# A change to a kernel

A Trainium2 kernel in Tile for eight cores. Each change is traced through the code before it is run; then its result is given, and at the end why.

## The inputs

From the reference program:

~~~python
D_MODEL = 1024
BATCH = 1
SEQ = 1024
DEPTH = 1
FOX_HEADS = 8
FOX_HEAD_DIM = 64
FOX_WIDTH = FOX_HEADS * FOX_HEAD_DIM
Q_BLOCK = 128
RWKV_HEADS = 8
RWKV_HEAD_DIM = 64
RWKV_WIDTH = RWKV_HEADS * RWKV_HEAD_DIM
DECAY_LORA = 64
AAA_LORA = 64
GATE_LORA = 128
LN_X_EPS = 64e-5
N_BRANCHES = 2
SHIFT_WIDTH = 3 * RWKV_WIDTH + DECAY_LORA + AAA_LORA + GATE_LORA
IN_SPLITS = [FOX_WIDTH, 2 * FOX_WIDTH, 3 * FOX_WIDTH, 3 * FOX_WIDTH + FOX_HEADS,
             3 * FOX_WIDTH + FOX_HEADS + SHIFT_WIDTH]
D_IN = 3 * FOX_WIDTH + FOX_HEADS + SHIFT_WIDTH + N_BRANCHES * D_MODEL
RWKV_SPLITS = [RWKV_WIDTH, 2 * RWKV_WIDTH, 3 * RWKV_WIDTH, 3 * RWKV_WIDTH + DECAY_LORA,
               3 * RWKV_WIDTH + DECAY_LORA + AAA_LORA]
N_GROUPS = 4
EXPERTS_PER_GROUP = 8
N_EXPERTS = N_GROUPS * EXPERTS_PER_GROUP
TOP_K = 2
D_EXPERT = 512
MOE_BLOCK = 128
NORM_EPS = 1e-6
kernel_name = 'fox_rwkv7_hmoe_adaln_block'
~~~

The reference program's inputs, by name, type and shape, before any split over the cores:

~~~text
x: bfloat16 [1, 1024, 1024]
c: bfloat16 [1, 1024]
ada_w: bfloat16 [1, 1024, 6144]
ada_b: bfloat16 [1, 6144]
norm1_g: bfloat16 [1, 1024]
w_in: bfloat16 [1, 1024, 5384]
fox_forget_b: bfloat16 [1, 8]
shift_mu: bfloat16 [1, 1792]
rwkv_w0: bfloat16 [1, 512]
rwkv_w2: bfloat16 [1, 64, 512]
rwkv_a0: bfloat16 [1, 512]
rwkv_a2: bfloat16 [1, 64, 512]
rwkv_g2: bfloat16 [1, 128, 512]
rwkv_k_k: bfloat16 [1, 512]
rwkv_k_a: bfloat16 [1, 512]
rwkv_r_k: bfloat16 [1, 8, 64]
ln_x_g: bfloat16 [1, 512]
ln_x_b: bfloat16 [1, 512]
w_out_fox: bfloat16 [1, 512, 1024]
w_out_rwkv: bfloat16 [1, 512, 1024]
w_o: bfloat16 [1, 1024, 1024]
norm2_g: bfloat16 [1, 1024]
router_group_w: bfloat16 [1, 1024, 4]
router_group_b: bfloat16 [1, 4]
router_expert_w: bfloat16 [1, 1024, 32]
router_expert_b: bfloat16 [1, 32]
exp_w1: bfloat16 [1, 32, 1024, 512]
exp_w3: bfloat16 [1, 32, 1024, 512]
exp_w2: bfloat16 [1, 32, 512, 1024]
final_g: bfloat16 [1024]
~~~

## The kernel

This version passes the check below. Parts that the changes do not touch are left out, as marked.

~~~python
import ml_dtypes
import numpy as np
from concourse import mybir, bass
from concourse.libnrt import TRN2_NUM_CORES_PER_NODE, PhysicalAddress, logical_to_physical_core_id
from concourse.replica_groups import get_dma_mask_from_physical
F32 = mybir.dt.float32
BF = mybir.dt.bfloat16
F16 = mybir.dt.float16
I32 = mybir.dt.int32
U32 = mybir.dt.uint32
A = mybir.ActivationFunctionType
O = mybir.AluOpType
AX = mybir.AxisListType
RG = [list(range(8))]
AXES = ("core_a", "core_b", "hbm")
DBG = False
DBG_NAMES = []
def input_shard_spec():
    return {
        "fox_forget_b": (None, AXES),
        "rwkv_w0": (None, AXES),
        "rwkv_a0": (None, AXES),
# ... lines 23 to 28 left out
        "rwkv_a2": (None, None, AXES),
        "rwkv_g2": (None, None, AXES),
        "exp_w1": (None, AXES, None, None),
        "exp_w3": (None, AXES, None, None),
        "exp_w2": (None, AXES, None, None),
    }
_SZ = {F32: 4, BF: 2, F16: 2, I32: 4, U32: 4}
class Arena:
    def __init__(self, pool, lo, hi):
        self.pool, self.lo, self.hi, self.cur, self.top = pool, lo, hi, lo, lo
    def t(self, shape, dt, name):
        n = _SZ[dt]
        for s in shape[1:]:
            n *= s
        n = (n + 31) // 32 * 32
        off = self.cur
        self.cur += n
        self.top = max(self.top, self.cur)
        assert self.cur <= self.hi, (name, self.cur, self.hi)
        return self.pool.tile(list(shape), dt, name=name, offset=off)
    def reset(self, to=None):
        self.cur = self.lo if to is None else to
def _consts():
    i = np.arange(128)
    s, t = i[:, None], i[None, :]
    parts = {}
    parts["mstrict"] = (s < t)
    parts["mincl"] = (s <= t)
    for k in range(7):
        d = 1 << k
        parts["lm%d" % k] = (s // (2 * d) == t // (2 * d)) & ((s // d) % 2 == 1) & ((t // d) % 2 == 0)
    parts["causal"] = np.where(t <= s, 0.0, -1e30)
    parts["iota"] = np.broadcast_to(t, (128, 128))
    names = list(parts)
    return names, np.concatenate([np.asarray(parts[n], np.float32) for n in names], axis=1).astype(ml_dtypes.bfloat16)
def kernel(tc, ins, outs):
    nc = tc.nc
    pid = nc.partition_id()
    V, S, G, T = nc.vector, nc.scalar, nc.gpsimd, nc.tensor
    cnames, carr = _consts()
    ctab = nc.inline_tensor(carr)
    idtab = nc.inline_tensor(np.eye(128, dtype=np.float32))
    notfirst = nc.inline_tensor(np.array([[0.0]] + [[1.0]] * 7, np.float32))
    tokid = np.zeros((128, 17), np.float32)
    tokid[:, 0:16:2] = np.arange(8)[None, :] * 128
    tokid[:, 1:16:2] = np.arange(128)[:, None] + 1
    tokid[:, 16] = 1024 + np.arange(128)
    ttab = nc.inline_tensor(tokid)
    H2d = nc.dram_tensor("h2_all", [1024, 1024], BF)
    modd = nc.dram_tensor("mod_rows", [48, 128], F32)
    Yd = [nc.dram_tensor("y_mine%d" % h, [1152, 512], BF) for h in range(2)]
    def dump(name, tile_ap, shape):
        if DBG:
            d = nc.dram_tensor("dbg_" + name, list(shape), tile_ap.dtype)
            DBG_NAMES.append("dbg_" + name)
            idx = tuple(slice(None) for _ in shape)
            nc.sync.dma_start(out=d[idx], in_=tile_ap)
    w_in = ins["w_in"][0]
    wk = w_in.rearrange("(k p) c -> p k c", p=128)
    K = 1024
    with tc.sbuf_pool(name="sb", bufs=1) as pool, tc.psum_pool(name="psp", bufs=8) as pp:
        P = Arena(pool, 0, 54 * K + 512)
        EX = Arena(pool, 111 * K, 207 * K)
        Gr = Arena(pool, 54 * K + 512, 86 * K + 512)
        R1 = Arena(pool, 86 * K + 512, 135 * K)
        R2 = Arena(pool, 135 * K, 207 * K + 512)
        LGa = Arena(pool, 135 * K, 143 * K)
        FX = Arena(pool, 143 * K, 155 * K)
        FX2 = FX
        R2.cur = 155 * K
        def ps(shape, dt=F32, name="ps", tag="ps"):
            return pp.tile(list(shape), dt, name=name, tag=tag, bufs={"ps": 4, "fx": 3, "gt": 1}[tag])
        ET = mybir.EngineType
        cT = P.t([128, 8], BF, "cT")
        nc.sync.dma_start(out=cT[:], in_=ins["c"][0].rearrange("(k p) -> p k", p=128))
        ident = P.t([128, 128], F32, "ident")
        nc.scalar.dma_start(out=ident[:], in_=idtab[:, :])
        adaw = ins["ada_w"][0].rearrange("(k p) c -> p k c", p=128)
        adaA = Gr.t([128, 8, 2, 128], BF, "adaA")
        for j, m in enumerate((1, 0)):
            nc.sync.dma_start(out=adaA[:, :, m, :], in_=adaw[:, :, bass.ds(pid * 128 + m * 1024, 128)])
        adab = P.t([128, 6], BF, "adab")
        nc.scalar.dma_start(out=adab[:], in_=ins["ada_b"][0].rearrange("(m r p) -> p r m", p=128, r=8)[:, bass.ds(pid, 1), :])
        n1g = P.t([128, 8], BF, "n1g")
        nc.scalar.dma_start(out=n1g[:], in_=ins["norm1_g"][0].rearrange("(k p) -> p k", p=128))
        Wraw = R1.t([128, 8, 642], BF, "Wraw")
        for c0, sl in ((64, bass.ds(pid * 64 + 2056, 64)), (0, bass.ds(pid * 64 + 1544, 64))):
            nc.sync.dma_start(out=Wraw[:, :, c0:c0 + 64], in_=wk[:, :, sl])
        xst = [Gr.t([128, 1024], BF, "xst%d" % i) for i in range(8)]
        xin = ins["x"][0]
        def load_x(i):
            nc.sync.dma_start(out=xst[i][:], in_=xin[i * 128:(i + 1) * 128, :])
        load_x(0)
        adaB = Gr.t([128, 8, 4, 128], BF, "adaB")
        prm = P.t([16, 128], BF, "prm")
        V.memset(prm[:], 0.0)
        nf = P.t([128, 1], F32, "nf")
        cst = P.t([128, carr.shape[1]], BF, "cst")
        C = {n: cst[:, i * 128:(i + 1) * 128] for i, n in enumerate(cnames)}
# ... lines 128 to 134 left out
        rbias = P.t([128, 36], BF, "rbias")
        tid = P.t([128, 17], F32, "tid")
        mu = ins["shift_mu"]
        rows = [mu[0:1, bass.ds(pid * 64, 64)], mu[0:1, bass.ds(pid * 64 + 512, 64)], mu[0:1, bass.ds(pid * 64 + 1024, 64)],
                ins["rwkv_w0"][0:1, :], ins["rwkv_a0"][0:1, :], ins["rwkv_k_k"][0:1, :], ins["rwkv_k_a"][0:1, :],
                ins["rwkv_r_k"][0, 0:1, :]]
        for i, r in enumerate(rows):
            nc.gpsimd.dma_start(out=prm[i:i + 1, 0:64], in_=r)
        nc.gpsimd.dma_start(out=prm[8:10, :], in_=mu[0:1, 1536:1792].rearrange("o (a b) -> (o a) b", a=2))
        nc.gpsimd.dma_start(out=nf[:], in_=notfirst[bass.ds(pid, 1), 0:1].to_broadcast([128, 1]))
        def small_loads():
            for i in range(1, 8):
                load_x(i)
            nc.sync.dma_start(out=Wraw[:, :, 128:192], in_=wk[:, :, bass.ds(pid * 64 + 2568, 64)])
            nc.sync.dma_start(out=Wraw[:, :, 386:642], in_=wk[:, :, 3080:3336])
            nc.sync.dma_start(out=cst[:], in_=ctab[:, :])
            for c0, sl in ((320, bass.ds(pid * 64 + 1024, 64)), (192, bass.ds(pid * 64, 64)), (256, bass.ds(pid * 64 + 512, 64))):
                nc.sync.dma_start(out=Wraw[:, :, c0:c0 + 64], in_=wk[:, :, sl])
            nc.sync.dma_start(out=Wraw[:, :, 384:385], in_=wk[:, :, bass.ds(pid + 1536, 1)])
            nc.sync.dma_start(out=w2s[0:64, :], in_=ins["rwkv_w2"][0])
            nc.sync.dma_start(out=w2s[64:128, :], in_=ins["rwkv_a2"][0])
            for m in range(4):
                nc.sync.dma_start(out=adaB[:, :, m, :], in_=adaw[:, :, bass.ds(pid * 128 + (m + 2) * 1024, 128)])
            nc.sync.dma_start(out=n2g[:], in_=ins["norm2_g"][0].rearrange("(k p) -> p k", p=128))
            nc.sync.dma_start(out=fb[:], in_=ins["fox_forget_b"][0:1, :].to_broadcast([128, 1]))
            nc.sync.dma_start(out=g2s[:], in_=ins["rwkv_g2"][0])
            nc.sync.dma_start(out=lgr[:], in_=ins["ln_x_g"][0:1, :].to_broadcast([128, 64]))
            nc.sync.dma_start(out=lbr[:], in_=ins["ln_x_b"][0:1, :].to_broadcast([128, 64]))
            nc.sync.dma_start(out=rw[:, :, 0:4], in_=ins["router_group_w"][0].rearrange("(k p) c -> p k c", p=128))
            nc.sync.dma_start(out=rw[:, :, 4:36], in_=ins["router_expert_w"][0].rearrange("(k p) c -> p k c", p=128))
            nc.sync.dma_start(out=rbias[:, 0:4], in_=ins["router_group_b"][0:1, :].to_broadcast([128, 4]))
            nc.sync.dma_start(out=rbias[:, 4:36], in_=ins["router_expert_b"][0:1, :].to_broadcast([128, 32]))
            nc.sync.dma_start(out=tid[:], in_=ttab[:, :])
        identb = P.t([128, 128], BF, "identb")
        identh = P.t([128, 128], F16, "identh")
        mhalf = P.t([128, 8], F32, "mhalf")
        V.memset(mhalf[:], -0.5)
        ones = P.t([128, 128], F32, "ones")
        V.memset(ones[:], 1.0)
        xt_off = R1.cur
        xTp = R1.t([128, 64 + 8192], BF, "xTp")
        V.memset(xTp[:, 0:64], 0.0)
# ... lines 177 to 183 left out
        WW = [Whi, Wlo]
        vw_off = R1.cur
        VW = R1.t([128, 8, 2, 65], BF, "VW")
        rsh = R1.t([128, 512], F32, "rsh")
        junk = FX.t([128, 1024], BF, "junk")
        FX.reset()
        def bcast(dst, col, terms, n):
            for c in range(n):
                for q in range(terms):
                    T.matmul(dst(c), col(c, q), identb[:], start=q == 0, stop=q == terms - 1)
        def split(dst, src, tmp):
            n = dst.shape[2]
            V.tensor_copy(dst[:, :, 0], src)
            for q in range(1, n):
                V.tensor_tensor(tmp, src if q == 1 else tmp, dst[:, :, q - 1], O.subtract)
                V.tensor_copy(dst[:, :, q], tmp)
        def proj_hj(j, hook=None):
            o = ps([128, 512], name="pj")
            for k in range(8):
                if k == 4 and hook:
                    hook()
                for q in range(2):
                    for h in range(2):
                        T.matmul(o[64 * h:64 * h + 64, :], WW[q][:, k, 64 * j:64 * j + 64], xT[:, k, h * 512:(h + 1) * 512],
                                 start=k == 0 and q == 0, stop=k == 7 and q == 1)
            return o
        pb_off = R2.cur
        tmpA = [R2.t([128, 512], F32, "tmpA%d" % i) for i in range(2)]
        qt = [R2.t([128, 520], F32, "qt%d" % i) for i in range(2)]
        tmpB = R2.t([128, 512], F32, "tmpB")
        rkv = [R2.t([128, 512], F32, "rkv%d" % j) for j in range(3)]
        rr, kx, vv = rkv
        kk_off = R2.cur
        qk = R2.t([128, 1024], F32, "qk")
        kk = R2.t([128, 512], F32, "kk")
        def mix_a(j, o, m):
            q, t = qt[j % 2], tmpA[j % 2]
            V.tensor_tensor(q[:, 1:513], o[:], rsh[:], O.mult)
            V.tensor_copy(q[0:64, 0:1], nbias[0:64, j:j + 1])
            V.tensor_copy(q[64:128, 0:1], q[0:64, 512:513])
            S.activation(t[:], q[:, 0:512], A.Identity, scale=pc[m], bias=bias[:, j:j + 1])
        def mix_b(j, om):
            V.scalar_tensor_tensor(rkv[j][:], qt[j % 2][:, 1:513], pc[om], tmpA[j % 2][:], O.mult, O.add)
        def tok_sum(dst, src, tag="fx"):
            pst = [ps([128, 4], name="pst%d" % h, tag=tag) for h in range(2)]
            for c in range(4):
                for h in range(2):
                    T.matmul(pst[h][:, c:c + 1], src[64 * h:64 * h + 64, c * 128:(c + 1) * 128], ones[64 * h:64 * h + 64, 0:1], start=True, stop=True)
            for h in range(2):
                V.tensor_copy(dst[:, 4 * h:4 * h + 4], pst[h][:])
# ... lines 234 to 236 left out
        def modpart(w, lo, n, nm, gated=()):
# ... lines 238 to 241 left out
            mine = P.t([128, n], F32, "mine" + nm)
            V.tensor_reduce(mine[:], pm[:, 0:n, :], AX.X, O.add)
            V.tensor_tensor(mine[:], mine[:], adab[:, lo:lo + n], O.add)
            for g in gated:
# ... lines 246 to 252 left out
        mincl = P.t([128, 128], F32, "mincl")
        H2 = [slice(0, 64), slice(64, 128)]
        FL = []
        def fill(n=1):
            for _ in range(n):
                if FL:
                    FL.pop(0)()
        man = tc.manual_schedule(engines={ET.PE, ET.DVE, ET.Activation, ET.Pool})
        man.__enter__()
        if True:
            csf = P.t([128, 8], F32, "csf")
# ... lines 264 to 288 left out
            def xload(i):
                tp = ps([128, 8, 128], BF, "tp")
                for k in range(8):
                    T.transpose(tp[:, k, :], xst[i][:, k * 128:(k + 1) * 128], identb[:])
                V.tensor_copy(xT[:, :, i * 128:(i + 1) * 128], tp[:])
                S.activation(junk[:], xst[i][:], A.Square, accum_out=ss[:, i:i + 1])
# ... lines 295 to 302 left out
            for k in range(8):
                if k in (0, 3, 6):
                    S.activation(Whi[:, k, 0:128], Wraw[:, k, 0:128], A.Identity, scale=gs1[:, k:k + 1])
                else:
                    G.tensor_scalar(Whi[:, k, 0:128], Wraw[:, k, 0:128], gs1[:, k:k + 1], None, O.mult)
                V.scalar_tensor_tensor(Wlo[:, k, 0:128], Wraw[:, k, 0:128], gs1[:, k:k + 1], Whi[:, k, 0:128], O.mult, O.subtract)
                if k % 2 == 1:
                    xload(4 + k // 2)
            def scale_w(hi, lo, c0, c1, eng):
                n = c1 - c0
                f = qk[:, 0:8 * n].rearrange("p (k c) -> p k c", k=8)
                G.tensor_tensor(f, Wraw[:, :, c0:c1], gs1[:].unsqueeze(2).to_broadcast([128, 8, n]), O.mult)
                if eng is S:
                    S.copy(hi, f)
                else:
                    G.tensor_copy(hi, f)
                G.tensor_tensor(lo, f, hi, O.subtract)
# ... lines 320 to 334 left out
            split(rsq, rstd[:], tm8[:])
            V.tensor_reduce(bias[:], pb[:], AX.X, O.add)
            nbias = P.t([128, 4], F32, "nbias")
            V.tensor_scalar(nbias[:], bias[:], -1.0, None, O.mult)
# ... lines 339 to 341 left out
            for h in range(2):
                pr = ps([128, 4, 128], name="pr", tag="fx")
                bcast(lambda c: pr[:, c, :], lambda c, q: rsq[:, 4 * h + c, q:q + 1].to_broadcast([128, 128]), 3, 4)
                S.copy(rsb[:, h * 512:(h + 1) * 512], pr[:].rearrange("p c t -> p (c t)"))
                prs.append(pr)
# ... lines 347 to 349 left out
            yo = FX2.t([128, 8, 129], F32, "yo")
            hts_off = P.cur
            hTs = P.t([128, 2, 8, 129], BF, "hTs")
            for k in range(8):
# ... lines 354 to 364 left out
            def pst_mm():
                for h in range(2):
                    pst.append(ps([128, 4], name="pst%d" % h, tag="fx"))
                for c in range(4):
                    for h in range(2):
                        T.matmul(pst[h][:, c:c + 1], tmpB[H2[h], c * 128:(c + 1) * 128], ones[H2[h], 0:1], start=True, stop=True)
            xl = FX2.t([128, 2, 128], F32, "xl")
            LM = [P.t([128, 2, 128], BF, "LM%d" % j) for j in range(2)]
            def lora_mix(j, n):
                V.tensor_scalar(xl[:, j, :], plw[:, j, 0:128], pc[n], None, O.mult)
                V.tensor_scalar(xl[:, j, 0:1], xl[:, j, 0:1], nf[:], None, O.mult)
                V.scalar_tensor_tensor(xl[:, j, :], plw[:, j, 1:129], pc["1" + n], xl[:, j, :], O.mult, O.add)
            def lora_hi(j):
                S.copy(LM[j][:, 0, :], xl[:, j, :])
            def lora_lo(j):
                V.tensor_tensor(LM[j][:, 1, :], xl[:, j, :], LM[j][:, 0, :], O.subtract)
# ... lines 381 to 394 left out
            LG = [LGa.t([128, 8, 2, 128], BF, "LG%d" % j) for j in range(2)]
# ... lines 396 to 421 left out
            VH = P.t([128, 8, 2, 64], BF, "VH")
            def vproj_mm(lo, n):
                pv = ps([128, 3, 2, 65], name="pv", tag="fx")
                for i in range(n):
                    for k in range(8):
                        T.matmul(pv[:, i], xT[:, k, (lo + i) * 128:(lo + i + 1) * 128], VW[:, k], start=k == 0, stop=k == 7)
                return pv
            vlo = pool.tile([128, 8, 65], F32, name="vlo", offset=R1.lo + 47328)
            def vproj_ev(lo, n, pv):
                S.copy(vf[:, lo:lo + n, :], pv[:, 0:n, 0, :])
                S.copy(vlo[:, lo:lo + n, :], pv[:, 0:n, 1, :])
            def vproj_end():
                G.tensor_tensor(vf[:], vf[:], vlo[:], O.add)
                G.tensor_tensor(vf[:], vf[:], rstd[:].unsqueeze(2).to_broadcast([128, 8, 65]), O.mult)
                G.tensor_tensor(vf[:], vf[:], vbb[:].unsqueeze(1).to_broadcast([128, 8, 65]), O.add)
                G.tensor_copy(z, vf[:, :, 64])
            pv0 = vproj_mm(0, 3)
            def lora2(lhs, pr):
                o = ps([128, 512], name="l2")
                for q in range(2):
                    for h in range(2):
                        T.matmul(o[64 * h:64 * h + 64, :], lhs, LG[0][pr, 4 * h:4 * h + 4, q, :], start=q == 0, stop=q == 1)
                return o
# ... lines 445 to 456 left out
            EH = float(np.exp(-0.5)) * 0.5
# ... lines 458 to 463 left out
            AR = R2.t([128, 4, 2, 128], F32, "AR")
# ... lines 465 to 480 left out
            def elementwise(c2):
                hs = slice(c2 * 256, c2 * 256 + 256)
                c4 = slice(2 * c2, 2 * c2 + 2)
                V.scalar_tensor_tensor(bt[:, hs], bt[:, hs], 0.5, iP[:, hs], O.mult, O.mult)
                V.scalar_tensor_tensor(AR[:, c4, 0, 1:128], v4(kk)[:, c4, 1:128], -1.0, v4(Pp)[:, c4, 0:127], O.mult, O.mult)
                V.tensor_scalar(AR[:, c4, 0, 0], v4(kk)[:, c4, 0], -1.0, None, O.mult)
                V.tensor_tensor(AR[:, c4, 1, :], v4(rr)[:, c4], v4(Pp)[:, c4], O.mult)
                V.tensor_tensor(kt[:, hs], kx[:, hs], iP[:, hs], O.mult)
# ... lines 489 to 504 left out
                        def u(h=h, k0=k0):
                            if k0 == 0:
                                st[h] = ps([128, 512], name="pqkj", tag="gt")
                            for k in (k0, k0 + 1):
                                for q in range(2):
                                    T.matmul(st[h][:], WW[q][:, k, 192:320], xT[:, k, h * 512:(h + 1) * 512], start=k == 0 and q == 0, stop=k == 7 and q == 1)
                            if k0 == 6:
                                V.tensor_tensor(qk[:, h * 512:(h + 1) * 512], st[h][:], rsb[:, h * 512:(h + 1) * 512], O.mult)
# ... lines 513 to 516 left out
            def load_gate(g4):
                Gr.cur = Gr.lo + 8 * K * (g4 % 2)
                w = Gr.t([128, 8, 512], BF, "wgt%d" % g4)
                if g4 < 2:
                    V.tensor_copy(w[:, 0, 0:1], LG[0][:, 0, 0, 0:1])
                nc.sync.dma_start(out=w[:], in_=wk[:, :, 3336 + 512 * g4:3848 + 512 * g4])
                wgt.append(w)
# ... lines 524 to 532 left out
            TM = [TMa[:, c] for c in range(8)]
# ... lines 534 to 537 left out
            RHS = [R1.t([128, 4, 128], F32, "RHS%d" % h) for h in range(2)]
# ... lines 539 to 548 left out
            QA = P.t([128, 1024], BF, "QA")
            KA = P.t([128, 1024], BF, "KA")
            KB = P.t([64, 1024], BF, "KB")
            tot = P.t([128, 8], F32, "tot")
            pre = P.t([128, 8], F32, "pre")
            def u_cum():
                pcu = ps([128, 2, 8], name="pcu", tag="fx")
                T.matmul(pcu[:, 0, :], mincl[:], lf, start=True, stop=True)
                T.matmul(pcu[:, 1, :], ones[:], lf, start=True, stop=True)
                V.memset(tot[:], 0.0)
                V.tensor_copy(tot[:, 1:8], pcu[:, 1, 0:7])
                V.tensor_tensor_scan(pre[:], ones[:, 0:8], tot[:], 0.0, O.mult, O.add)
                V.tensor_tensor(cum[:], pcu[:, 0, :], pre[:], O.add)
                V.tensor_scalar(cum[:], cum[:], -8.0, None, O.mult)
                split(cuq, cum[:], tm8[:])
            def u_ncb(h):
                pr = ps([128, 4, 128], name="prc", tag="fx")
                bcast(lambda c: pr[:, c, :], lambda c, q: cuq[:, 4 * h + c, q:q + 1].to_broadcast([128, 128]), 3, 4)
                S.copy(ncb[:, h * 512:(h + 1) * 512], pr[:].rearrange("p c t -> p (c t)"))
                G.tensor_tensor(ncd[:, 4 * h:4 * h + 4, :], ncb[:, h * 512:(h + 1) * 512].rearrange("p (c t) -> p c t", c=4), C["causal"].unsqueeze(1).to_broadcast([128, 4, 128]), O.add)
            def u_qka():
                G.tensor_scalar(qk[:], qk[:], bias[:, 3:4], None, O.add)
                G.tensor_copy(QA[0:64, :], qk[0:64, :])
                G.tensor_copy(KA[64:128, :], qk[64:128, :])
                G.tensor_tensor(QA[64:128, :], qk[0:64, :], QA[0:64, :], O.subtract)
            def u_qkb():
                G.tensor_tensor(KB[:], qk[64:128, :], KA[64:128, :], O.subtract)
                G.tensor_copy(KA[0:64, :], KA[64:128, :])
            plk = ps([128, 2, 4, 64], name="plk", tag="fx")
            def plk_mm(c):
                for h in range(2):
                    T.matmul(plk[:, h, c, :], CMt[4 * h + c][:, 2, :], TM[4 * h + c][:, 2, :], start=True, stop=True)
# ... lines 581 to 664 left out
            QT = R2.t([128, 4, 128], F32, "QT")
# ... lines 666 to 671 left out
            OT = R2.t([128, 8, 128], F32, "OT")
            OF = R2.t([128, 8, 64], F32, "OF")
# ... lines 674 to 677 left out
            def u_gg():
                pg = ps([128, 8, 64], name="pgg", tag="fx")
                for i in range(8):
                    for q in range(2):
                        T.matmul(pg[:, i, :], LG[1][:, i, q, :], g2s[:], start=q == 0, stop=q == 1)
                S.copy(gg[:], pg[:])
                tok_sum(bst, tmpB)
            def u_gb():
                G.tensor_tensor(gB[:], TMa[:, :, 2, :], bst[:].unsqueeze(2).to_broadcast([128, 8, 64]), O.mult)
                G.tensor_tensor(gB[:], gB[:], bcv(lbr[:], 8), O.add)
                G.tensor_tensor(gB[:], gB[:], gg[:], O.mult)
                G.tensor_tensor(gg[:], gg[:], bcv(lgr[:], 8), O.mult)
            def u_vh():
                G.tensor_copy(VH[:, :, 0, :], vf[:, :, 0:64])
                G.tensor_tensor(VH[:, :, 1, :], vf[:, :, 0:64], VH[:, :, 0, :], O.subtract)
# ... lines 693 to 736 left out
            WU = [R1.t([128, 4, 128], F32, "WU%d" % h) for h in range(2)]
# ... lines 738 to 759 left out
            Pb = [pool.tile([128, 1024], BF, name="Pb%d" % i, offset=pb_off + 2 * K * i) for i in range(2)]
            PT = [pool.tile([128, 8, 128], BF, name="PT%d" % i, offset=pb_off + 4 * K + 2 * K * i) for i in range(2)]
            mx = P.t([128, 8, 4], F32, "mx")
            rs = P.t([128, 8, 2], F32, "rs")
            def foxA(i):
# ... lines 765 to 768 left out
                for b in range((n + 511) // 512):
# ... lines 770 to 773 left out
                    lim = min(b * 512 + w, i * 128)
                    for lo, hi, c_ in ((b * 512, lim, ncb[:, b * 512:lim]), (max(lim, b * 512), b * 512 + w, ncd[:, i, :])):
                        if hi > lo:
                            V.tensor_tensor_reduce(out=sx[:, lo:hi], in0=o[:, lo - b * 512:hi - b * 512], in1=c_, scale=-0.125, scalar=init,
                                                   op0=O.add, op1=O.min, accum_out=mx[:, i, b + (2 if hi > i * 128 else 0):b + (3 if hi > i * 128 else 1)])
                            init = mx[:, i, b + (2 if hi > i * 128 else 0):b + (3 if hi > i * 128 else 1)]
                S.activation(pbx[:, 0:n], sx[:, 0:n], A.Exp, bias=init, scale=-1.0, accum_out=rs[:, i, 0:1])
            def foxB(i):
                pbx, ptx = Pb[i % 2], PT[i % 2]
                tp = ps([128, 8, 128], BF, "tpp")
                for k in range(i + 1):
                    T.transpose(tp[:, k, :], pbx[:, k * 128:(k + 1) * 128], identb[:])
                V.reciprocal(rs[:, i, 1:2], rs[:, i, 0:1])
                S.copy(ptx[:, 0:i + 1, :], tp[:, 0:i + 1, :])
            def foxC(i):
                ptx = PT[i % 2]
                po = ps([128, 2, 64], name="po")
                for k in range(i + 1):
                    T.matmul(po[:], ptx[:, k, :], VH[:, k], start=k == 0, stop=k == i)
                S.activation(OF[:, i, :], po[:, 0, :], A.Identity, scale=rs[:, i, 1:2])
                V.scalar_tensor_tensor(OT[:, i, bass.ds(fcol, 64)], po[:, 1, :], rs[:, i, 1:2], OF[:, i, :], O.mult, O.add)
            fox = []
            blocks = [7, 6, 5, 4, 3, 2, 1, 0]
# ... lines 797 to 807 left out
            def drive(c):
                o = pgs[H2[(c + 1) // 4], c, :]
                T.matmul(o, TM[c][:, 0, :], WU[c // 4][:, c % 4, 64:128], start=True, stop=False)
                T.matmul(o, TM[c][:, 1, :], TM[c][:, 2, :], start=False, stop=True)
            def g0(op, lo, hi):
                V.tensor_tensor(G0[op, lo:hi, :], pgs[op, lo:hi, :], Pend[op, lo:hi].unsqueeze(2).to_broadcast([64, hi - lo, 64]), O.mult)
            def nmat(h):
                for c in range(4):
                    T.matmul(pn[H2[h], c, :], WU[h][:, c, 0:64], TM[4 * h + c][:, 0, :], start=True, stop=True)
                V.tensor_tensor(Nm[H2[h]], pn[H2[h]], ident[H2[h], H2[h]].unsqueeze(1).to_broadcast([64, 4, 64]), O.add)
            def qmat(h):
                pq = ps([128, 4, 128], name="pq", tag="fx")
                for c in range(4):
                    T.matmul(pq[H2[h], c, :], WU[h][:, c, 0:64], CMt[4 * h + c][:, 1, :], start=True, stop=True)
                V.tensor_tensor(QT[H2[h]], pq[H2[h]], AR[H2[h], :, 1, :], O.add)
            for c in range(3):
# ... lines 824 to 829 left out
            def readout(c):
                h = c // 4
                T.matmul(pY[:, c, :], CMt[c][:, 1, :], WU[h][:, c % 4, 64:128], start=True, stop=False)
                T.matmul(pY[:, c, :], CMt[c][:, 3, :], TM[c][:, 2, :], start=False, stop=c == 0)
                if c > 0:
                    T.matmul(pY[:, c, :], QT[H2[h], c % 4, :], St[H2[h], c, :], start=False, stop=True)
            def step(c):
                op = H2[(c + 1) // 4]
                pch = ps([128, 64], name="pch", tag="fx")
                T.matmul(pch[op, :], Nm[H2[c // 4], c % 4, :], St[H2[c // 4], c, :], start=True, stop=True)
                V.scalar_tensor_tensor(St[op, c + 1, :], pch[op, :], Pend[op, c:c + 1], G0[op, c, :], O.mult, O.add)
            def gn1(lo, hi):
                n = hi - lo
                py = pY[:, lo:hi, :]
                y_, q_, sl = Yt[:, lo:hi, :], Ys[:, lo:hi, :], slice(lo, hi)
                V.tensor_reduce(yst[:, 0, sl], py, AX.X, O.add)
                V.tensor_scalar(yst[:, 0, sl], yst[:, 0, sl], 1.0 / 64, None, O.mult)
                V.tensor_tensor(y_, py, yst[:, 0, sl].unsqueeze(2).to_broadcast([128, n, 64]), O.subtract)
                S.activation(q_, y_, A.Square)
                V.tensor_reduce(yst[:, 1, sl], q_, AX.X, O.add)
                V.tensor_scalar(yst[:, 1, sl], yst[:, 1, sl], 1.0 / 64, 64e-5, O.mult, O.add)
                G.tensor_tensor(yst[:, 2, sl], yst[:, 1, sl], mhalf[:, sl], O.pow)
            def gn2(lo, hi):
                for c in range(lo, hi):
                    V.scalar_tensor_tensor(Yt[:, c, :], Yt[:, c, :], yst[:, 2, c:c + 1], gg[:, c, :], O.mult, O.mult)
                V.tensor_tensor(OT[:, lo:hi, bass.ds(rcol, 64)], Yt[:, lo:hi, :], gB[:, lo:hi, :], O.add)
            step(1)
            drive(3)
# ... lines 858 to 882 left out
            for u in gu[:9]:
                u()
            Gr.reset(Gr.lo + 16 * K)
            wrk = Gr.t([128, 4, 1024], BF, "wrk")
            wfx = Gr.t([128, 4, 1024], BF, "wfx")
            wfr = ins["w_out_fox"][0]
            nc.sync.dma_start(out=wrk[:], in_=ins["w_out_rwkv"][0].rearrange("(k p) d -> p k d", p=128))
# ... lines 890 to 892 left out
            xo = P.t([128, 1024], BF, "xo")
            nc.sync.dma_start(out=xo[:], in_=xin[bass.ds(pid * 128, 128), :])
            xog = pool.tile([128, 1024], F32, name="xog", offset=R1.lo + 12 * K)
            G.tensor_tensor(xog[:], rowt["gs2"][:], xo[:], O.mult)
            G.tensor_tensor(rowt["gs2"][:], rowt["gs2"][:], rowt["gt1"][:], O.mult)
            Gr.reset()
            wo = [Gr.t([128, 4, 1024], BF, "wo0"), pool.tile([128, 4, 1024], BF, name="wo1", offset=180 * K)]
            for i in range(2):
                nc.sync.dma_start(out=wo[i][:], in_=ins["w_o"][0, 512 * i:512 * i + 512, :].rearrange("(k p) d -> p k d", p=128))
            man = tc.manual_schedule(engines={ET.PE, ET.DVE, ET.Activation})
            man.__enter__()
            SND = pool.tile([128, 8, 2, 128], BF, name="SND", offset=qa_off)
            for h in range(2):
# ... lines 906 to 910 left out
            for u in gu[9:]:
                u()
        R1.reset(R1.lo + 18 * K)
        RCV = R1.t([128, 9, 2, 128], BF, "RCV")
        lows, highs = RCV[0:64, 1:9], RCV[64:128, 0:8]
        with tc.collective(replica_groups=RG, shared_outs=[lows, highs], sems=1) as cc:
            (recv,) = cc.sems
            inc = 0
            for hf, dst in ((slice(0, 64), lows), (slice(64, 128), highs)):
                inc += cc.remote_dma_broadcast_einops(dst.rearrange("p r q t -> p r (q t)"), SND[hf].rearrange("p r q t -> p r (q t)"), remote_sem=recv, rearrange="R p S f -> S p R f")
            cc.wait_inc(recv, inc, acquire=[lows, highs])
# ... lines 922 to 927 left out
        def load_expert(e, parts, after):
            for w_, n in ((w1s[e], "exp_w1"), (w3s[e], "exp_w3"), (w2e[e], "exp_w2")):
                if n[-1] in parts:
                    V.tensor_copy(w_[:, 0, 0:1], after)
                    nc.sync.dma_start(out=w_[:], in_=ins[n][0, e].rearrange("(k p) f -> p k f", p=128))
        load_expert(0, "132", RCV[:, 1, 0, 0:1])
        load_expert(1, "132", RCV[:, 1, 0, 0:1])
        load_expert(2, "13", RCV[:, 1, 0, 0:1])
        R1.reset()
        mgf = R1.t([128, 8, 128], F32, "mgf")
        mtmp = R1.t([128, 8, 128], F32, "mtmp")
# ... lines 939 to 941 left out
        for d4 in range(2):
# ... lines 943 to 946 left out
            for m in range(4):
                dd = slice((d4 * 4 + m) * 128, (d4 * 4 + m + 1) * 128)
                for i in range(4):
                    for q in range(2):
                        T.matmul(prw[:, m, :], wrk[:, i, dd], RCV[:, 2 * i + 1, q, :], start=i == 0 and q == 0, stop=i == 3 and q == 1)
            for m in range(4):
                dd = slice((d4 * 4 + m) * 128, (d4 * 4 + m + 1) * 128)
                for i in range(4):
                    for q in range(2):
                        T.matmul(pf[:, m, :], wfx[:, i, dd], RCV[:, (2 * i + 2) % 8, q, :], start=i == 0 and q == 0, stop=i == 3 and q == 1)
        for d4 in range(2):
            ds_ = slice(d4 * 4, d4 * 4 + 4)
            V.tensor_tensor(mtmp[:, ds_], prs[d4][:], gates[:, 8 + d4 * 4:12 + d4 * 4], O.mult)
            V.tensor_tensor(mgf[:, ds_], pfs[d4][:], gates[:, d4 * 4:d4 * 4 + 4], O.mult)
# ... lines 961 to 963 left out
            for h in range(2):
                for q in range(2):
                    for k in range(d4 * 4, d4 * 4 + 4):
                        T.matmul(pxo[h][:], mgs[:, q, k, :], wo[k // 4][:, k % 4, h * 512:(h + 1) * 512], start=k == 0 and q == 0, stop=k == 7 and q == 1)
        Gr.reset(Gr.lo + 16 * K)
        x1 = Gr.t([128, 1024], F32, "x1")
        jk = Gr.t([128, 512], BF, "jk")
        fgr = Gr.t([128, 1024], BF, "fgr")
        gx = Gr.cur
        xg = Gr.t([128, 1024], F32, "xg")
        R1.reset()
        xgs = R1.t([128, 2, 1024], BF, "xgs")
        xTs = R1.t([128, 8, 2, 128], BF, "xTs")
        R1.reset(R1.lo + 16 * K)
        s2 = P.t([128, 4], F32, "s2")
        plg = ps([128, 36], name="plg", tag="gt")
        hss = [slice(h * 512, (h + 1) * 512) for h in range(2)]
        tpx = [ps([128, 4, 2, 128], BF, "tpx", tag="fx") for h in range(2)]
        for h in range(2):
# ... lines 983 to 992 left out
        for h in range(2):
            if h == 0:
                S.copy(xTs[:, 0:4, 0, :], tpx[0][:, :, 0, :])
                V.tensor_copy(xTs[:, 0:4, 1, :], tpx[0][:, :, 1, :])
            else:
                V.tensor_copy(xTs[:, 4:8, 0, :], tpx[1][:, :, 0, :])
                V.tensor_copy(xTs[:, 4:8, 1, :], tpx[1][:, :, 1, :])
# ... lines 1000 to 1006 left out
        G.tensor_tensor(s2[:, 3:4], s2[:, 2:3], mhalf[:, 0:1], O.pow)
        lg = R1.t([128, 36], F32, "lg")
        V.scalar_tensor_tensor(lg[:], plg[:], s2[:, 3:4], rb2[:], O.mult, O.add)
        dump("lg", lg[:], (128, 36))
        sm = R1.t([128, 16], F32, "sm")
        e4 = R1.t([128, 4], F32, "e4")
        el = R1.t([128, 4, 8], F32, "el")
        oh = R1.t([128, 2, 32], F32, "oh")
        V.tensor_reduce(sm[:, 0:1], lg[:, 0:4], AX.X, O.max)
        V.tensor_scalar(sm[:, 1:2], sm[:, 0:1], -1.0, None, O.mult)
        S.activation(e4[:], lg[:, 0:4], A.Exp, bias=sm[:, 1:2], accum_out=sm[:, 2:3])
        h2m = R1.t([128, 1024], BF, "h2m")
        S.activation(xg[:, 0:512], xg[:, 0:512], A.Identity, scale=s2[:, 3:4])
        G.tensor_tensor(h2m[:, 0:512], xg[:, 0:512], rowt["sh2"][:, 0:512], O.add)
        S.activation(xg[:, 512:1024], xg[:, 512:1024], A.Identity, scale=s2[:, 3:4])
        G.tensor_tensor(h2m[:, 512:1024], xg[:, 512:1024], rowt["sh2"][:, 512:1024], O.add)
        m4 = R1.t([128, 4], F32, "m4")
        V.tensor_scalar(m4[:], lg[:, 0:4], sm[:, 0:1], -1e30, O.is_lt, O.mult)
        V.tensor_tensor(el[:], lg[:, 4:36].rearrange("p (g e) -> p g e", g=4), m4[:].unsqueeze(2).to_broadcast([128, 4, 8]), O.add)
        elf = el[:].rearrange("p g e -> p (g e)")
        V.tensor_reduce(sm[:, 4:5], elf, AX.X, O.max)
        V.tensor_scalar(oh[:, 0, :], elf, sm[:, 4:5], None, O.is_equal)
        V.scalar_tensor_tensor(oh[:, 1, :], oh[:, 0, :], -1e30, elf, O.mult, O.add)
        V.tensor_reduce(sm[:, 5:6], oh[:, 1, :], AX.X, O.max)
        V.tensor_scalar(oh[:, 1, :], oh[:, 1, :], sm[:, 5:6], None, O.is_equal)
        V.tensor_tensor(sm[:, 6:7], sm[:, 5:6], sm[:, 4:5], O.subtract)
        S.activation(sm[:, 7:8], sm[:, 6:7], A.Exp)
        V.reciprocal(sm[:, 3:4], sm[:, 2:3])
        V.tensor_scalar(sm[:, 8:9], sm[:, 7:8], 1.0, None, O.add)
        V.reciprocal(sm[:, 9:10], sm[:, 8:9])
        V.tensor_tensor(sm[:, 10:11], sm[:, 9:10], sm[:, 3:4], O.mult)
        V.tensor_tensor(sm[:, 11:12], sm[:, 10:11], sm[:, 7:8], O.mult)
        Wt = R1.t([128, 32], F32, "Wt")
        V.tensor_scalar(Wt[:], oh[:, 0, :], sm[:, 10:11], None, O.mult)
        V.scalar_tensor_tensor(Wt[:], oh[:, 1, :], sm[:, 11:12], Wt[:], O.mult, O.add)
        dump("Wt", Wt[:], (128, 32))
        man.__exit__(None, None, None)
        WA = P.t([128, 8, 32], F32, "WA")
        with tc.collective(replica_groups=RG, shared_outs=[WA[:], H2d[:, :]], sems=2) as cc:
            r1, r2 = cc.sems
            i1 = cc.remote_dma_broadcast_einops(WA[:], Wt[:], remote_sem=r1, repeat="R p f -> S p R f")
            i2 = cc.remote_dma_broadcast_einops(H2d[:, :], h2m[:], remote_sem=r2, repeat="R p f -> S (R p) f")
            cc.wait_inc(r1, i1, acquire=[WA[:]])
            cc.wait_inc(r2, i2, acquire=[H2d[:, :]])
        R1.reset()
        my = R1.t([128, 8, 4], F32, "my")
        V.tensor_copy(my[:], WA[:, :, bass.ds(pid * 4, 4)])
        msk = R1.t([128, 8, 4], F32, "msk")
        V.tensor_scalar(msk[:], my[:], 0.0, None, O.not_equal)
        mf = msk[:].rearrange("p a b -> p (a b)")
        prk = ps([128, 2, 32], name="prk")
        T.matmul(prk[:, 0, :], mincl[:], mf, start=True, stop=True)
        T.matmul(prk[:, 1, :], ones[:], mf, start=True, stop=True)
        rk = R1.t([128, 8, 4], F32, "rk")
        tt = R1.t([128, 9, 4], F32, "tt")
        V.memset(tt[:, 0, :], 0.0)
        for e in range(4):
            V.tensor_tensor_scan(tt[:, 1:9, e], ones[:, 0:8], prk[:, 1, :].rearrange("p (a b) -> p a b", b=4)[:, :, e], 0.0, O.mult, O.add)
        V.tensor_tensor(rk[:], prk[:, 0, :].rearrange("p (a b) -> p a b", b=4), tt[:, 0:8, :], O.add)
        slot = R1.t([128, 8, 4], F32, "slot")
        V.tensor_tensor(slot[:], rk[:], msk[:], O.mult)
        V.tensor_scalar(slot[:], slot[:], -1.0, None, O.add)
        cmx = R1.t([128, 1], F32, "cmx")
        V.tensor_reduce(cmx[:], tt[:, 8, :], AX.X, O.max)
        thr = R1.t([1, 8], F32, "thr")
        nex = R1.t([1, 1], F32, "nex")
        nexi = R1.t([1, 1], I32, "nexi")
        V.tensor_scalar(thr[:], C["iota"][0:1, 1:9], 128.0, cmx[0:1, :], O.mult, O.is_lt)
        V.tensor_reduce(nex[:], thr[:], AX.X, O.add)
        V.tensor_copy(nexi[:], nex[:])
        nextra = nc.values_load(nexi[:], min_val=0, max_val=7)
        tw = R1.t([128, 8, 4, 4], BF, "tw")
        V.tensor_copy(tw[:, :, :, 0:2], tid[:, 0:16].rearrange("p (a b) -> p a b", b=2).unsqueeze(2).to_broadcast([128, 8, 4, 2]))
        V.tensor_copy(tw[:, :, :, 2], my[:])
        V.tensor_tensor(tw[:, :, :, 3], my[:], tw[:, :, :, 2], O.subtract)
        oneh = R1.t([128, 2, 8, 128], BF, "oneh")
        Xi = [R1.t([128, 1024], BF, "Xi%d" % i) for i in range(4)]
        xi = [R1.t([128, 8, 128], BF, "xi%d" % i) for i in range(2)]
        act = [R1.t([128, 4, 128], BF, "act%d" % i) for i in range(2)]
        Gr.cur = gx
        sg = Gr.t([128, 4, 128], F32, "sg")
        OE = [R1.t([128, 2, 512], BF, "OE%d" % i) for i in range(2)]
        sidx = R1.t([128, 4, 4], F32, "sidx")
        gidx = R1.t([128, 2, 4], U32, "gidx")
        wsl = R1.t([128, 4], F32, "wsl")
        emp = R1.t([128, 4], F32, "emp")
        def moe_block(first):
            for e in range(4):
                for i in range(8):
                    V.tensor_scalar(oneh[:, e % 2, i, :], C["iota"], slot[:, i, e:e + 1], None, O.is_equal)
                pid_ = ps([128, 4], name="pid")
                for i in range(8):
                    T.matmul(pid_[:], oneh[:, e % 2, i, :], tw[:, i, e, :], start=i == 0, stop=i == 7)
                ee = slice(e, e + 1)
                V.tensor_copy(sidx[:, e, :], pid_[:])
                V.tensor_tensor(sidx[:, e, 0:1], sidx[:, e, 0:1], sidx[:, e, 1:2], O.add)
                V.tensor_scalar(gidx[:, 0, ee], sidx[:, e, 0:1], -1.0, 0.0, O.add, O.max)
                V.tensor_scalar(emp[:, ee], sidx[:, e, 0:1], 0.0, tid[:, 16:17], O.is_equal, O.mult)
                V.scalar_tensor_tensor(gidx[:, 1, ee], gidx[:, 0, ee], 1.0, emp[:, ee], O.mult, O.add)
                V.tensor_tensor(wsl[:, ee], sidx[:, e, 2:3], sidx[:, e, 3:4], O.add)
                G.indirect_dma_start(out=Xi[e][:], out_offset=None, in_=H2d[:, :], in_offset=bass.IndirectOffsetOnAxis(ap=gidx[:, 0, ee], axis=0))
            if first:
                V.tensor_copy(fgr[:, 0:1], Xi[3][:, 0:1])
                nc.sync.dma_start(out=fgr[:], in_=ins["final_g"][:].unsqueeze(0).to_broadcast([128, 1024]))
                load_expert(2, "2", Xi[3][:, 0:1])
                load_expert(3, "132", Xi[3][:, 0:1])
            for e in range(4):
                ee = slice(e, e + 1)
                x_ = xi[e % 2]
                tp = ps([128, 8, 128], BF, "tpe", tag="fx")
                for k in range(8):
                    T.transpose(tp[:, k, :], Xi[e][:, k * 128:(k + 1) * 128], identb[:])
                V.tensor_copy(x_[:], tp[:])
                p1_ = ps([128, 4, 128], name="pe1")
                p3_ = ps([128, 4, 128], name="pe3")
                for po_, w_ in ((p1_, w1s[e]), (p3_, w3s[e])):
                    for f in range(4):
                        for k in range(8):
                            T.matmul(po_[:, f, :], w_[:, k, f * 128:(f + 1) * 128], x_[:, k, :], start=k == 0, stop=k == 7)
                ac = act[e % 2]
                S.activation(sg[:], p1_[:], A.Tanh, scale=0.5)
                V.scalar_tensor_tensor(sg[:], sg[:], 1.0, p1_[:], O.add, O.mult)
                V.scalar_tensor_tensor(ac[:], sg[:], 0.5, p3_[:], O.mult, O.mult)
                for d2 in range(2):
                    pw_ = ps([128, 512], name="pew")
                    for f in range(4):
                        T.matmul(pw_[:], ac[:, f, :], w2e[e][:, f, d2 * 512:(d2 + 1) * 512], start=f == 0, stop=f == 3)
                    S.activation(OE[e % 2][:, d2, :], pw_[:], A.Identity, scale=wsl[:, ee])
                    G.indirect_dma_start(out=Yd[d2][:, :], out_offset=bass.IndirectOffsetOnAxis(ap=gidx[:, 1, ee], axis=0), in_=OE[e % 2][:, d2, :], in_offset=None, compute_op=O.add)
        moe_block(True)
        with tc.If(nextra > 0):
            with tc.For_i(0, nextra, 1):
                V.tensor_scalar(slot[:], slot[:], -128.0, None, O.add)
                moe_block(False)
        Gr.reset()
        yrc = [Gr.t([128, 8, 256], BF, "yrc%d" % h) for h in range(4)]
        Gr.cur = gx
        with tc.collective(replica_groups=RG, shared_outs=[y[:] for y in yrc], sems=4) as cc:
            incs = [cc.remote_dma_broadcast_einops(yrc[h][:], Yd[h // 2][0:1024, 256 * (h % 2):256 * (h % 2) + 256], remote_sem=cc.sems[h], rearrange="R (S p) d -> S p R d") for h in range(4)]
            for h in range(4):
                cc.wait_inc(cc.sems[h], incs[h], acquire=[yrc[h][:]])
        x2 = Gr.t([128, 1024], F32, "x2")
        om = Gr.t([128, 1024], BF, "om")
        s4 = P.t([128, 4], F32, "s4")
        with tc.manual_schedule(engines={ET.PE, ET.DVE, ET.Activation}):
            for h in range(4):
                hs = slice(h * 256, (h + 1) * 256)
                py_ = ps([128, 256], name="pys")
                for r in range(8):
                    T.matmul(py_[:], identb[:], yrc[h][:, r, :], start=r == 0, stop=r == 7)
                V.tensor_tensor(x2[:, hs], py_[:], rowt["gt2"][:, hs], O.mult)
                V.tensor_tensor(x2[:, hs], x2[:, hs], x1[:, hs], O.add)
                S.activation(om[:, hs], x2[:, hs], A.Square, accum_out=s4[:, h:h + 1])
                (G if h < 3 else V).tensor_tensor(x2[:, hs], x2[:, hs], fgr[:, hs], O.mult)
            V.tensor_reduce(s2[:, 2:3], s4[:], AX.X, O.add)
            V.tensor_scalar(s2[:, 2:3], s2[:, 2:3], 1.0 / 1024, 1e-6, O.mult, O.add)
            G.tensor_tensor(s2[:, 3:4], s2[:, 2:3], mhalf[:, 0:1], O.pow)
            S.activation(om[:, 0:512], x2[:, 0:512], A.Identity, scale=s2[:, 3:4])
            V.tensor_scalar(om[:, 512:1024], x2[:, 512:1024], s2[:, 3:4], None, O.mult)
        oal = [R1.t([128, 1024], BF, "oal%d" % r) for r in range(1, 8)]
        with tc.collective(replica_groups=RG, shared_outs=[o[:] for o in oal], sems=7) as cc:
            for arm in tc.SwitchCoreId([ET.Pool], n=TRN2_NUM_CORES_PER_NODE):
                rank = arm.logical % 8
                phys0 = logical_to_physical_core_id(arm.logical - rank)
                if rank:
                    to = PhysicalAddress.from_phys(phys0)
                    mask = get_dma_mask_from_physical(arm.pa.phys, phys0)
                    cc.remote_dma(oal[rank - 1][:], om[:], remote_sem=cc.sems[rank - 1], pid=to.pnc, routing_id=to.rid, dma_engine_mask=mask)
                else:
                    cc.wait_entry_barrier(synchronizes=[o[:] for o in oal])
                    for r in range(1, 8):
                        mask = get_dma_mask_from_physical(logical_to_physical_core_id(arm.logical + r), phys0)
                        cc.wait_inc(cc.sems[r - 1], mask.bit_count(), acquire=[oal[r - 1][:]])
        orow = outs[0][0].rearrange("(r p) d -> p r d", p=128)
        with tc.If(pid == 0):
            nc.sync.dma_start(out=orow[:, 0, :], in_=om[:])
            for r in range(1, 8):
                (nc.sync if r < 4 else nc.scalar).dma_start(out=orow[:, r, :], in_=oal[r - 1][:])
        if DBG:
            print("USE P", P.top, "G", Gr.top - Gr.lo, "R1", R1.top - R1.lo, "R2", R2.top - R2.lo)
~~~

## The check

Each version is built for the chip and then run in the instruction-level simulator with its race detector on. The run must end, and the outputs must be finite and agree with the reference within bounds. A version can fail by a data race, a semaphore race, a deadlock, NaN or inf, wrong values, a read of memory that it has not written, or a refusal by the build. The simulator fills memory that was never written with NaN and refuses most reads of bytes that still belong to an earlier tile. Tile gives a tile its slot at its first write; tiles of one tag take their slots in the order in which the code first writes them, while other ready work may be reordered; a deadlock over slots is found when the kernel is built.

## Change 1, to the kernel above

~~~diff
--- before.py
+++ after.py
@@ -71,7 +71,7 @@
     notfirst = nc.inline_tensor(np.array([[0.0]] + [[1.0]] * 7, np.float32))
     tokid = np.zeros((128, 17), np.float32)
     tokid[:, 0:16:2] = np.arange(8)[None, :] * 128
-    tokid[:, 1:16:2] = np.arange(128)[:, None] + 1
+    tokid[:, 1:16:2] = np.arange(128)[:, None]
     tokid[:, 16] = 1024 + np.arange(128)
     ttab = nc.inline_tensor(tokid)
     H2d = nc.dram_tensor("h2_all", [1024, 1024], BF)
@@ -1049,63 +1049,61 @@
             cc.wait_inc(r1, i1, acquire=[WA[:]])
             cc.wait_inc(r2, i2, acquire=[H2d[:, :]])
         R1.reset()
+        tw = R1.t([128, 8, 4, 5], BF, "tw")
+        V.tensor_copy(tw[:, :, :, 0:2], tid[:, 0:16].rearrange("p (a b) -> p a b", b=2).unsqueeze(2).to_broadcast([128, 8, 4, 2]))
+        V.memset(tw[:, :, :, 4], 1.0)
+        tt = R1.t([128, 9, 4], F32, "tt")
+        V.memset(tt[:, 0, :], 0.0)
+        man = tc.manual_schedule(engines={ET.DVE, ET.PE})
+        man.__enter__()
         my = R1.t([128, 8, 4], F32, "my")
         V.tensor_copy(my[:], WA[:, :, bass.ds(pid * 4, 4)])
         msk = R1.t([128, 8, 4], F32, "msk")
         V.tensor_scalar(msk[:], my[:], 0.0, None, O.not_equal)
         mf = msk[:].rearrange("p a b -> p (a b)")
         prk = ps([128, 2, 32], name="prk")
+        T.matmul(prk[:, 1, :], ones[:], mf, start=True, stop=True)
         T.matmul(prk[:, 0, :], mincl[:], mf, start=True, stop=True)
-        T.matmul(prk[:, 1, :], ones[:], mf, start=True, stop=True)
         rk = R1.t([128, 8, 4], F32, "rk")
-        tt = R1.t([128, 9, 4], F32, "tt")
-        V.memset(tt[:, 0, :], 0.0)
         for e in range(4):
             V.tensor_tensor_scan(tt[:, 1:9, e], ones[:, 0:8], prk[:, 1, :].rearrange("p (a b) -> p a b", b=4)[:, :, e], 0.0, O.mult, O.add)
         V.tensor_tensor(rk[:], prk[:, 0, :].rearrange("p (a b) -> p a b", b=4), tt[:, 0:8, :], O.add)
         slot = R1.t([128, 8, 4], F32, "slot")
         V.tensor_tensor(slot[:], rk[:], msk[:], O.mult)
         V.tensor_scalar(slot[:], slot[:], -1.0, None, O.add)
-        cmx = R1.t([128, 1], F32, "cmx")
-        V.tensor_reduce(cmx[:], tt[:, 8, :], AX.X, O.max)
-        thr = R1.t([1, 8], F32, "thr")
-        nex = R1.t([1, 1], F32, "nex")
-        nexi = R1.t([1, 1], I32, "nexi")
-        V.tensor_scalar(thr[:], C["iota"][0:1, 1:9], 128.0, cmx[0:1, :], O.mult, O.is_lt)
-        V.tensor_reduce(nex[:], thr[:], AX.X, O.add)
-        V.tensor_copy(nexi[:], nex[:])
-        nextra = nc.values_load(nexi[:], min_val=0, max_val=7)
-        tw = R1.t([128, 8, 4, 4], BF, "tw")
-        V.tensor_copy(tw[:, :, :, 0:2], tid[:, 0:16].rearrange("p (a b) -> p a b", b=2).unsqueeze(2).to_broadcast([128, 8, 4, 2]))
         V.tensor_copy(tw[:, :, :, 2], my[:])
         V.tensor_tensor(tw[:, :, :, 3], my[:], tw[:, :, :, 2], O.subtract)
-        oneh = R1.t([128, 2, 8, 128], BF, "oneh")
-        Xi = [R1.t([128, 1024], BF, "Xi%d" % i) for i in range(4)]
+        Gr.reset()
+        oneh = Gr.t([128, 4, 8, 128], BF, "oneh")
+        Xi = [Gr.t([128, 1024], BF, "Xi%d" % i) for i in range(4)]
+        assert Gr.cur <= Gr.lo + 16 * K
         xi = [R1.t([128, 8, 128], BF, "xi%d" % i) for i in range(2)]
         act = [R1.t([128, 4, 128], BF, "act%d" % i) for i in range(2)]
         Gr.cur = gx
         sg = Gr.t([128, 4, 128], F32, "sg")
         OE = [R1.t([128, 2, 512], BF, "OE%d" % i) for i in range(2)]
-        sidx = R1.t([128, 4, 4], F32, "sidx")
         gidx = R1.t([128, 2, 4], U32, "gidx")
         wsl = R1.t([128, 4], F32, "wsl")
         emp = R1.t([128, 4], F32, "emp")
         def moe_block(first):
-            for e in range(4):
+            psl = ps([128, 4, 5], name="psl")
+            for e in (0, 2, 1, 3):
+                eng = G if e == 2 else V
                 for i in range(8):
-                    V.tensor_scalar(oneh[:, e % 2, i, :], C["iota"], slot[:, i, e:e + 1], None, O.is_equal)
-                pid_ = ps([128, 4], name="pid")
-                for i in range(8):
-                    T.matmul(pid_[:], oneh[:, e % 2, i, :], tw[:, i, e, :], start=i == 0, stop=i == 7)
-                ee = slice(e, e + 1)
-                V.tensor_copy(sidx[:, e, :], pid_[:])
-                V.tensor_tensor(sidx[:, e, 0:1], sidx[:, e, 0:1], sidx[:, e, 1:2], O.add)
-                V.tensor_scalar(gidx[:, 0, ee], sidx[:, e, 0:1], -1.0, 0.0, O.add, O.max)
-                V.tensor_scalar(emp[:, ee], sidx[:, e, 0:1], 0.0, tid[:, 16:17], O.is_equal, O.mult)
-                V.scalar_tensor_tensor(gidx[:, 1, ee], gidx[:, 0, ee], 1.0, emp[:, ee], O.mult, O.add)
-                V.tensor_tensor(wsl[:, ee], sidx[:, e, 2:3], sidx[:, e, 3:4], O.add)
-                G.indirect_dma_start(out=Xi[e][:], out_offset=None, in_=H2d[:, :], in_offset=bass.IndirectOffsetOnAxis(ap=gidx[:, 0, ee], axis=0))
+                    eng.tensor_scalar(oneh[:, e, i, :], C["iota"], slot[:, i, e:e + 1], None, O.is_equal)
+                if e == 2:
+                    continue
+                for f in ((1, 2) if e == 1 else (e,)):
+                    for i in range(8):
+                        T.matmul(psl[:, f, :], oneh[:, f, i, :], tw[:, i, f, :], start=i == 0, stop=i == 7)
+                    V.tensor_scalar(gidx[:, 0, f:f + 1], psl[:, f, 0:1], psl[:, f, 1:2], None, O.add)
+                    G.indirect_dma_start(out=Xi[f][:], out_offset=None, in_=H2d[:, :], in_offset=bass.IndirectOffsetOnAxis(ap=gidx[:, 0, f:f + 1], axis=0))
+            V.tensor_scalar(emp[:], psl[:, :, 4], 0.0, tid[:, 16:17], O.is_equal, O.mult)
+            V.tensor_tensor(gidx[:, 1, :], gidx[:, 0, :], emp[:], O.add)
+            V.tensor_copy(wsl[:], psl[:, :, 2])
+            V.tensor_tensor(wsl[:], wsl[:], psl[:, :, 3], O.add)
             if first:
+                man.__exit__(None, None, None)
                 V.tensor_copy(fgr[:, 0:1], Xi[3][:, 0:1])
                 nc.sync.dma_start(out=fgr[:], in_=ins["final_g"][:].unsqueeze(0).to_broadcast([128, 1024]))
                 load_expert(2, "2", Xi[3][:, 0:1])
@@ -1134,6 +1132,15 @@
                     S.activation(OE[e % 2][:, d2, :], pw_[:], A.Identity, scale=wsl[:, ee])
                     G.indirect_dma_start(out=Yd[d2][:, :], out_offset=bass.IndirectOffsetOnAxis(ap=gidx[:, 1, ee], axis=0), in_=OE[e % 2][:, d2, :], in_offset=None, compute_op=O.add)
         moe_block(True)
+        cmx = R1.t([128, 1], F32, "cmx")
+        V.tensor_reduce(cmx[:], tt[:, 8, :], AX.X, O.max)
+        thr = R1.t([1, 8], F32, "thr")
+        nex = R1.t([1, 1], F32, "nex")
+        nexi = R1.t([1, 1], I32, "nexi")
+        V.tensor_scalar(thr[:], C["iota"][0:1, 1:9], 128.0, cmx[0:1, :], O.mult, O.is_lt)
+        V.tensor_reduce(nex[:], thr[:], AX.X, O.add)
+        V.tensor_copy(nexi[:], nex[:])
+        nextra = nc.values_load(nexi[:], min_val=0, max_val=7)
         with tc.If(nextra > 0):
             with tc.For_i(0, nextra, 1):
                 V.tensor_scalar(slot[:], slot[:], -128.0, None, O.add)
~~~

### Trace

1. Hunks in order.
 - `tokid[:, 1:16:2]` drops its `+ 1`, so `tid` now holds a zero-based token offset.
 - `tw` grows from 4 to 5 columns (column 4 is 1.0), and with `tt` it is built first in R1.
 - A manual schedule over DVE and PE opens.
 - The two `prk` matmuls swap (PSUM tag "ps").
 - The `cmx`…`nextra` chain moves after `moe_block(True)`.
 - `oneh` becomes [128,4,8,128]; it and `Xi` move from R1 to Gr.lo. `sidx` goes.
 - `pid_` per expert becomes one `psl` [128,4,5]. Expert order is 0,2,1,3, with expert 2's one-hot on GpSimd. `gidx`, `emp` and `wsl` are formed straight from PSUM.
 - The manual schedule exits inside `if first:`.

2. Index arithmetic. Even columns of `tid` are 128·i and odd ones are p. For the token at i=7, p=127, columns 0 and 1 give 896 and 127, both exact in BF, and the fp32 sum is 1023, the last row of `H2d`. For i=0, p=0 the index is 0. An empty slot has no one-hot match, so it also gives 0. Does row 0 then collide with "empty"? Emptiness is now `psl[:, :, 4]` == 0.0, where column 4 sums ones: 1 for a filled slot, 0 for an empty one. `emp` becomes 1024+p only for empties, and `gidx[:, 1, :]` = 0 + 1024 + p, at most 1151 of 1152 rows. The old −1 and max(0) are not needed.

3. Are all five `tw` columns written before the first `psl` matmul? Columns 0:2 come from `tid` and column 4 from the memset, both before the manual schedule opens. Columns 2 and 3 come from `V.tensor_copy(tw[:, :, :, 2], my[:])` and the subtract, ahead of `moe_block`. The rhs `tw[:, i, f, :]` starts at (4i+f)·10 bytes, even, so element-aligned for BF. Each `psl[:, f, :]` starts at 20f bytes, a multiple of 4.

4. `prk`. Both halves use `start=True` in one bank. The second matmul clears bits, not data, and nothing accumulates later. The scan reads half 1 possibly while PE writes half 0. That is a same-bank pair of two engines within one tensor, which Tile serializes in traced order; the matmul of half 0 is traced before the scan. No collision.

5. `psl` groups. PE order is f=0 (i=0..7), f=1, f=2, f=3. Each group closes before the next `start`, so clearing the zero region of the bank loses no open partial sum; the PSUM page of the Trainium skill says bits are cleared and bytes the matmul does not write keep their data. Columns 0–4 of f=0 survive for `emp` and `wsl`. Between groups VectorE reads `psl[:, f, 0:1]`; the next group's first matmul is held until that read ends by the same bank tracking. The final reads of columns 2, 3 and 4 follow f=3's last matmul. All four f are written: e=0 gives 0, e=2 continues, e=1 gives 1 and 2, e=3 gives 3.

6. Operand rules. `V.tensor_scalar(gidx[...], psl[:, f, 0:1], psl[:, f, 1:2], None, O.add)` has one tensor from PSUM and one pointer scalar from PSUM. The Trainium skill allows one PSUM tensor input on VectorE and says pointer scalars do not count. `wsl` copies column 2 to SBUF first, then adds column 3, again with one PSUM input. `gidx` plus `emp` mixes U32 and F32; the old `scalar_tensor_tensor` had the same two dtypes, and values up to 1151 are exact in fp32. GpSimd's `eng.tensor_scalar` touches `C["iota"]`, `slot` and `oneh`, all SBUF; PSUM is not involved. The Trainium skill does not list GpSimd's comparison ops. It describes these cores as running ordinary elementwise work, and nothing printed refuses this one.

7. Can the order lock? DVE in order: one-hots of 0, `gidx0`, one-hots of 1, `gidx1`, `gidx2`, one-hots of 3, `gidx3`. PE in order: groups 0,1,2,3. Group 2 needs GpSimd's eight compares. Those need only `slot` and `iota`. Pool is outside the manual set; its gather 0 waits on `gidx0`, which waits on group 0 only. Gather 1 waits on `gidx1`, from group 1. Even with gathers 0 and 1 ahead of the compares on Pool, nothing there waits on group 2, so no cycle exists. Gather 2 depends on the compares and so cannot usefully precede them. Slots: `prk` and `psl` take two of four "ps" slots; `pe1`, `pe3` and `pew` come later, and `psl` is released by `wsl`, which depends on no later tile.

8. Space in Gr. `oneh` is 4·8·128·2 = 8192 bytes and `Xi` is 4·2048 = 8192, total 16384. The assert permits exactly 16 K. `x1` begins at Gr.lo+16K, so it is untouched; `gx` is Gr.lo+23K, where `sg` goes. Does anything live remain below 16 K? `wo0` (8192 bytes) and the gate weights lay there; `wo` is read by the `pxo` matmuls before `x1`, and Tile orders the new first writes behind those readers. Are expert weights there? Twelve tiles of 8 K fill EX, 111 K to 207 K, exactly 96 K, though their allocation lines are left out. `rowt["gt2"]` is needed after `yrc`, which already covered these 16 K in the old version, so it cannot sit there.

9. Remote writes. `yrc` lands at Gr.lo to +16K, now over `oneh` and `Xi`. Might a peer write while this core still transposes `Xi`? `yrc` is in `shared_outs`, and the collective's ready signal is what peers wait for; Tile ties it to the release of the overlapped tiles. `oal` starts lower in R1, since about 12 K left. R1 now holds roughly 11.3 K, below the old extent, and its overlapped tiles are dead by then; `shared_outs` guards it likewise.

10. Moved chain. `cmx` reads `tt[:, 8, :]` after the block. `tt` has its own R1 bytes, no later R1 allocation resets the cursor, and `moe_block` does not write it. `nextra` is still loaded before `tc.If(nextra > 0)`. `slot` is decremented by 128 only inside the loop.

11. Loop trips. `moe_block(False)` allocates a fresh `psl` and never reaches `man.__exit__`. After subtracting 128, masked slots are −129 and match nothing. Rewrites of `gidx`, `oneh` and `Xi` in the loop's first trip are held behind their readers in `moe_block(True)` by tracked dependencies. For the first trip `man` is the object entered just above, read through the closure, so the pair balances.

12. Weighing. No fault was found on a printed line. The riskiest new access is the shared `psl` bank, read by VectorE between groups. It closes on the non-overlapping `start=i == 0, stop=i == 7` groups together with Tile's serialization of one tensor's bank. Residual doubt lies in the builder accepting the GpSimd compare and the mixed-dtype add, and in unseen tiles of Gr. The forecast is a pass.

Verdict before the run: it passes the check (chance of passing: 84 in 100).

### Result

The version passed the check.

## Why change 1 passed

A near version deadlocked:

~~~text
concourse.bass_interp.DeadlockException: Deadlock detected!
Tile cmx_2928 (needed by I-2929, InstTensorReduce from kernel.py::1134) is waiting for a slot of tag 'offset=116288 bytes=32 bufs=1 align_bytes=32' of pool 'sb' (bufs=1); live tiles on the bytes of that tag's free slots: w1s0_2094.
Tile gidx_2441 (needed by I-2461, InstTensorScalarPtr from kernel.py::1097) is waiting for a slot of tag 'offset=116192 bytes=32 bufs=1 align_bytes=32' of pool 'sb' (bufs=1); live tiles on the bytes of that tag's free slots: w1s0_2094.
If tiles on the same bytes must be live at the same time, give one of them other bytes, for example with offset= or a larger ring window.
[cut]
~~~

From that version to this one:

~~~diff
--- before.py
+++ after.py
@@ -1074,6 +1074,8 @@
         V.tensor_copy(tw[:, :, :, 2], my[:])
         V.tensor_tensor(tw[:, :, :, 3], my[:], tw[:, :, :, 2], O.subtract)
-        oneh = R1.t([128, 4, 8, 128], BF, "oneh")
-        Xi = [R1.t([128, 1024], BF, "Xi%d" % i) for i in range(4)]
+        Gr.reset()
+        oneh = Gr.t([128, 4, 8, 128], BF, "oneh")
+        Xi = [Gr.t([128, 1024], BF, "Xi%d" % i) for i in range(4)]
+        assert Gr.cur <= Gr.lo + 16 * K
         xi = [R1.t([128, 8, 128], BF, "xi%d" % i) for i in range(2)]
         act = [R1.t([128, 4, 128], BF, "act%d" % i) for i in range(2)]
~~~

The place most easily broken is the byte budget of `R1`. It starts at 86 K + 512 = 88,576, and `EX` starts at 111 K = 113,664; the message shows `w1s0` live above that, on the bytes at 116,192 and 116,288. A small tile allocated past 25,088 bytes of `R1` therefore shares bytes with a loaded expert weight.

In the near version `oneh` and `Xi` stand in `R1`. Sums: 992 (`tw`, `tt`, `my`, `msk`, `rk`, `slot`) + 8,192 + 8,192 + 4,096 (`xi`) + 2,048 (`act`) + 4,096 (`OE`) = 27,616. So `gidx` falls at 116,192 and `cmx`, after three 32-byte tiles, at 116,288, exactly the message's offsets. `gidx` needs `w1s0` released; `w1s0` is last read by expert matmuls, which need `Xi`, gathered through `gidx`. The cycle is closed; the build stops.

`Gr.reset()` with `Gr.t` for `oneh` and `Xi` moves 16,384 bytes out: `gidx` becomes 99,808 and the last small tile, `nexi`, ends at 100,032. Below `x1`, `Gr` has exactly 16 K. The printed last holder of its lower 8 K, `wo0`, is read by the earlier `pxo` matmuls; its upper 8 K held gate weights, whose readers are on left-out lines. The pass shows that no cycle arises. The starting kernel's `R1` tiles up to `emp`, the last before `oal`, ended at 23,744 bytes, inside 25,088. The rule, from the message: tiles on the same bytes cannot be live together.

The trace in hindsight. The deciding fact is only half reached. Step 7 tests slot cycles for PSUM alone, and step 9 notes that `R1` is "below the old extent" without measuring it against `EX`. Step 8 states `EX` from 111 K and fits `oneh` and `Xi` into 16,384 bytes of `Gr`, but never asks why they left `R1`. The forecast therefore rests partly on space that was not summed. Step 8's placement of the twelve weights rested on left-out lines; the message confirms `w1s0` on those bytes. The pass settles, for the checker, step 12's doubts over the GpSimd compare, the mixed-dtype add and unseen `Gr` tiles. Nothing is settled for the chip (not run).

To carry over. When a change enlarges a tile in an arena that runs into bytes where loaded weights are live, add up the new offsets of every tile after it and check that none on the path to those weights' last reader lands on them.
